# A change to a kernel

A Trainium2 kernel in raw Bass. Each change is traced through the code before it is run; then its result is given, and at the end why.

## The inputs

From the reference program:

~~~python
D_MODEL = 1024
BATCH = 1
SEQ = 128
DEPTH = 2
DEC_BATCH = 1
DEC_SEQ = 128
PAST_LEN = 128
GRID_W = 64
D_CONV = 512
N_HEADS = 8
HEAD_DIM = 64
V_DIM = 2 * HEAD_DIM
ATTN_W = N_HEADS * V_DIM
AXIS_DIM = HEAD_DIM // 2
ROPE_BASE = 10000.0
Q_BLOCK = 128
D_FF = 2816
N_EXPERTS = 8
TOP_K = 2
D_FF_EXPERT = 1408
N_DENSE = (DEPTH + 1) // 2
N_MOE = DEPTH // 2
ALPHA = (2 * DEPTH) ** 0.25
BETA = (8 * DEPTH) ** -0.25
LN_EPS = 1e-5
D_IN = 3 * D_CONV + 3 * ATTN_W + 2 * D_MODEL
IN_SPLITS = [D_CONV, 2 * D_CONV, 3 * D_CONV, 3 * D_CONV + ATTN_W, 3 * D_CONV + 2 * ATTN_W,
             3 * D_CONV + 3 * ATTN_W, 3 * D_CONV + 3 * ATTN_W + D_MODEL]
kernel_name = 'hybrid_diffusion_conv_diffattn_step'
_drawn_inputs = setup_inputs
def setup_inputs(seed: int = 0) -> dict:
    key = jax.random.key(seed)
    ks = iter(jax.random.split(key, 40))
    def nrm(shape, scale):
        return jax.random.normal(next(ks), shape, jnp.float32) * scale
    d = D_MODEL
    return {
        'x_prompt': nrm((BATCH, SEQ, d), 1.0),
        'x_sample': nrm((DEC_BATCH, DEC_SEQ, d), 1.0),
        'cache_k': nrm((DEC_BATCH, DEPTH, N_HEADS, PAST_LEN, V_DIM), 1.0),
        'cache_v': nrm((DEC_BATCH, DEPTH, N_HEADS, PAST_LEN, V_DIM), 1.0),
        'c': nrm((DEC_BATCH, d), 1.0),
        'c_ctx': nrm((d,), 1.0),
        'ln_in_g': 1.0 + nrm((d,), 0.02),
        'ln_in_b': nrm((d,), 0.02),
        'ada_w': nrm((DEPTH, d, 6 * d), 0.5 * d ** -0.5),
        'ada_b': nrm((DEPTH, 6 * d), 0.02),
        'w_in': nrm((DEPTH, d, D_IN), d ** -0.5),
        'conv_w': nrm((DEPTH, 3, D_CONV), 0.5),
        'conv_b': nrm((DEPTH, D_CONV), 0.02),
        'w_conv_out': nrm((DEPTH, D_CONV, d), D_CONV ** -0.5),
        'lam_q1': nrm((DEPTH, HEAD_DIM), 0.1),
        'lam_k1': nrm((DEPTH, HEAD_DIM), 0.1),
        'lam_q2': nrm((DEPTH, HEAD_DIM), 0.1),
        'lam_k2': nrm((DEPTH, HEAD_DIM), 0.1),
        'subln_g': 1.0 + nrm((DEPTH, V_DIM), 0.02),
        'w_attn_out': nrm((DEPTH, ATTN_W, d), ATTN_W ** -0.5),
        'w_out': nrm((DEPTH, d, d), BETA * d ** -0.5),
        'ln1_g': 1.0 + nrm((DEPTH, d), 0.02),
        'ln1_b': nrm((DEPTH, d), 0.02),
        'ln2_g': 1.0 + nrm((DEPTH, d), 0.02),
        'ln2_b': nrm((DEPTH, d), 0.02),
        'ffn_w_gate': nrm((N_DENSE, d, D_FF), d ** -0.5),
        'ffn_w_up': nrm((N_DENSE, d, D_FF), d ** -0.5),
        'ffn_w_down': nrm((N_DENSE, D_FF, d), BETA * D_FF ** -0.5),
        'moe_router': nrm((N_MOE, d, N_EXPERTS), d ** -0.5),
        'moe_w_gate': nrm((N_MOE, N_EXPERTS, d, D_FF_EXPERT), d ** -0.5),
        'moe_w_up': nrm((N_MOE, N_EXPERTS, d, D_FF_EXPERT), d ** -0.5),
        'moe_w_down': nrm((N_MOE, N_EXPERTS, D_FF_EXPERT, d), BETA * D_FF_EXPERT ** -0.5),
    }
def setup_inputs(seed=0):
    import zlib
    import numpy as np
    out = dict(_drawn_inputs(seed))
    spreads = {}
    factors = {'ln_in_b': 2.677,
     'conv_b': 31.312,
     'lam_q1': 7.013,
     'lam_k1': 8.0,
     'lam_q2': 6.765,
     'lam_k2': 8.0,
     'subln_g': 39.687,
     'ln_in_g': 2.774}
    for name, (base, spread) in spreads.items():
        noise = np.random.default_rng([zlib.crc32(name.encode()), seed]).standard_normal(out[name].shape)
        drawn = base * np.exp(spread * noise) if base else spread * noise
        out[name] = __import__('jax').numpy.asarray(drawn.astype(out[name].dtype))
    for name, factor in factors.items():
        out[name] = (out[name] * factor).astype(out[name].dtype)
    return out
~~~

## The kernel

This version passes the check below. Parts that the changes do not touch are left out, as marked.

~~~python
import math
from contextlib import ExitStack
import concourse.bass as bass
from concourse import mybir
F32 = mybir.dt.float32
F32R = mybir.dt.float32r
ALU = mybir.AluOpType
ACT = mybir.ActivationFunctionType
AX_X = mybir.AxisListType.X
P = 128
D = 1024
KD = D // P
T = 128
G = 2
DEPTH = 2
# ... lines 16 to 24 left out
COL = 512
D_IN = 6656
IN_BLOCKS = D_IN // COL
ADA_BLOCKS = 6 * D // COL
QUAD = 4
QUADS = DEPTH * ADA_BLOCKS // QUAD
WIDE = (COL, COL, FF - 2 * COL)
ALPHA = (2 * DEPTH) ** 0.25
EPS = 1e-5
SCALE = HD ** -0.5
SLOTS = 3
# ... lines 36 to 43 left out
B_GB, B_GC, B_U, B_Q, B_K, B_V, B_GCONV, B_GATTN = 0, 1, 2, 3, 5, 7, 9, 11
V_CW, V_CB, V_SG, V_LAYER = 0, 12, 16, 17
V_LN = V_CW + V_LAYER * DEPTH
N_VEC = 5 * DEPTH + 8 + 1
def program(nc, a, out):
    with ExitStack() as ctx:
        def sb(name, shape, dt=F32):
            return ctx.enter_context(nc.sbuf_tensor(name, shape, dt))
        def sem(name):
            return ctx.enter_context(nc.semaphore(name))
# ... lines 54 to 56 left out
        xT_hi = sb("xT_hi", [P, KD, G, T], F32R)
        xT_lo = sb("xT_lo", [P, KD, G, T], F32R)
        hT_hi = sb("hT_hi", [P, KF, G, T], F32R)
        hT_lo = sb("hT_lo", [P, KF, G, T], F32R)
        work = sb("work", [P, IN_BLOCKS, G * COL])
        x = sb("x", [P, G, D])
# ... lines 63 to 65 left out
        ident = sb("ident", [P, P])
        ada_rows = sb("ada_rows", [P, 2, COL])
        pick = sb("pick", [P, G * QUAD])
        cond = sb("cond", [P, G, KD])
        cond_st = sb("cond_st", [P, KD, 32 + G * (QUAD - 1)])
        adaT = sb("adaT", [P, DEPTH, 6, KD, G])
        modA = sb("modA", [P, 2 * DEPTH, KD, G])
        modB = sb("modB", [P, 2 * DEPTH, KD, G])
# ... lines 74 to 85 left out
        sublng = sb("sublng", [P, DEPTH])
# ... lines 87 to 90 left out
        r_raw = sb("r_raw", [P, KD, NE])
        r_hi = sb("r_hi", [P, KD, 66], F32R)
        r_lo = sb("r_lo", [P, KD, 66], F32R)
        iota = sb("iota", [P, NE])
        rt = sb("rt", [P, 8, G, NE])
        rs = sb("rs", [P, 8, G])
        one_hot = sb("one_hot", [P, G, NE])
        before = sb("before", [P, P])
        all_ones = sb("all_ones", [P, P])
        over = sb("over", [P, 5, NE])
        wide = sb("wide", [P, 3, 2 * NE])
        row_f = sb("row_f", [P, 2, G])
        row_no = sb("row_no", [P, 2, G], mybir.dt.uint32)
        plan_f = sb("plan_f", [P, 8])
        plan = sb("plan", [P, 8], mybir.dt.int32)
        pad = sb("pad", [P, G, T + 2])
        cv = sb("cv", [P, G, T])
# ... lines 108 to 113 stand in the diff
        modulated = flat[:, B_Q * 1024:(B_Q + 2) * 1024].rearrange("p (g k t) -> p g k t", g=G, k=KD)
        gate_bc = [[flat[:, b * 1024:(b + 1) * 1024] for b in bs] for bs in ((B_K, B_K + 1), (B_U, B_GATTN + 1))]
        h = flat[:, B_GCONV * 1024:B_GCONV * 1024 + G * FF].rearrange("p (g f) -> p g f", g=G)
        tokens = flat[:, B_K * 1024:(B_K + 2) * 1024].rearrange("p (g d) -> p g d", g=G)
        logits = flat[0:NE, B_GCONV * 1024 + FF + G * T:B_GCONV * 1024 + FF + 2 * G * T]
        x_slot, y_slot = tokens[:, 0, :], tokens[:, 1, :]
        best_y = [flat[:, b * 1024:(b + 2) * 1024].rearrange("p (g d) -> p g d", g=G) for b in (B_Q, B_GCONV)]
        att = flat[:, B_GATTN * 1024:(B_GATTN + 2) * 1024]
        e_buf = att[:, 0:1024].rearrange("p (b s k) -> p b s k", b=2, s=2)
        p_buf = att[:, 1024:1536].rearrange("p (b k) -> p b k", b=2)
        pT_buf = att[:, 1536:2048].rearrange("p (b k) -> p b k", b=2)
        vec_rows, bias_rows, c_rows = (flat[:, 12288 + i * P:12288 + (i + 1) * P] for i in range(3))
        ln_gb = [flat[:, b * 1024:(b + 2) * 1024].rearrange("p (w d) -> p w d", w=2) for b in (B_GCONV, 0, 0, 0, 0)]
        rope_t = flat[:, B_U * 1024:(B_U + 1) * 1024]
        sq = lamv[:, 0:2, :].rearrange("p a d -> p (a d)")
        def blk(b, g):
            return work[:, b, g * COL:(g + 1) * COL]
# ... lines 131 to 148 left out
        raw_in = [[sem(f"raw_in{i}_{u}") for u in range(2)] for i in range(SLOTS)]
        hi_done = sem("hi_done")
        lo_done = sem("lo_done")
        parts_free = sem("parts_free")
        in_out0 = sem("in_out0")
        in_out1 = sem("in_out1")
        ld_vec, ld_x, ld_small, ld_lam = sem("ld_vec"), sem("ld_x"), sem("ld_small"), sem("ld_lam")
        ld_c, ld_cache, ld_ln = sem("ld_c"), sem("ld_cache"), sem("ld_ln")
        stored, kv_kept = sem("stored"), sem("kv_kept")
        ident_ok, const_ok = sem("ident_ok"), sem("const_ok")
        pool_s, dve_s, act_s = sem("pool_s"), sem("dve_s"), sem("act_s")
        c_zero, c_t, silu_ok, cond_zero, ada_sum, ada_out = (
            sem(n) for n in ("c_zero", "c_t", "silu_ok", "cond_zero", "ada_sum", "ada_out"))
        vec_t, vec_ok = sem("vec_t"), sem("vec_ok")
        stats_ok, std_ok, nmr_ok, xhat_ok, x_ok = (sem(n) for n in ("stats_ok", "std_ok", "nmr_ok", "xhat_ok", "x_ok"))
        group_out = sem("group_out")
        ada_cols, ada_kept, coef_ok = sem("ada_cols"), sem("ada_kept"), sem("coef_ok")
        xhat_t, mod_act, mod_dve, mod_hi, mod_ok = (sem(n) for n in ("xhat_t", "mod_act", "mod_dve", "mod_hi", "mod_ok"))
        gcu_ok, conv_t, conv_f, conv_hi, conv_ok = (
            sem(n) for n in ("gcu_ok", "conv_t", "conv_f", "conv_hi", "conv_ok"))
        conv_out = sem("conv_out")
        lam_dot, lam_exp, roped = sem("lam_dot"), sem("lam_exp"), sem("roped")
        j_qk, j_qkT, j_s, j_max, j_exp, j_p, j_pT, j_pTc, j_o, j_oc, j_sq = (
            sem(n) for n in ("j_qk", "j_qkT", "j_s", "j_max", "j_exp", "j_p", "j_pT", "j_pTc", "j_o", "j_oc", "j_sq"))
# ... lines 173 to 179 stand in the diff
        y_ok, y_sent, y_kept, y_gated = (sem(n) for n in ("y_ok", "y_sent", "y_kept", "y_gated"))
        y_in = [[sem(f"y_in{i}_{g}") for g in range(G)] for i in range(2)]
        r_zero, r_parts, r_mm, r_row, r_col, r_max, r_exp = (
            sem(n) for n in ("r_zero", "r_parts", "r_mm", "r_row", "r_col", "r_max", "r_exp"))
        Q_LAYER = (IN_BLOCKS + 5) // SLOTS
        Q_EXPERT = PER_EXPERT // SLOTS
        turn0 = [0, Q_LAYER + DENSE_PARTS * Q_EXPERT]
        N_FIXED = (turn0[1] + Q_LAYER) * SLOTS
        TICKS = PARTS * IN_BLOCKS
        STEP0 = 2 * PARTS + 2
        LATE_GATE = 9
        GCU_AT = PARTS * LATE_GATE
        CONV_AT = [GCU_AT + 1 + 3 * c for c in range(KC)]
        def job_at(tick, behind):
# ... lines 194 to 213 left out
        for l in range(DEPTH):
# ... lines 215 to 224 left out
        RAW0 = DEPTH * ADA_BLOCKS // SLOTS
# ... lines 226 to 231 left out
        FULL = (COL, 4)
        KINDS = [(n, 4) for n in WIDE for _ in range(2)] + [(COL, k1 - k0) for k0, k1 in DOWN]
        def cut(kind, unit):
            n, chunks = kind
# ... lines 236 to 245 left out
        def _(sp):
            def free(i):
                if i >= 2 * SLOTS:
                    kind, n, half = stream[i - 2 * SLOTS]
                    if kind == "ada":
# ... lines 251 to 258 left out
            def rows(w, half, k0, k1):
                return w[k0 * P:k1 * P, half * COL:(half + 1) * COL].rearrange("(k p) n -> p k n", p=P), k1 - k0, COL
            def expert_part(j, half, wg, wu, wd):
                if j < 2 * CHUNKS:
                    return columns((wg, wu)[j % 2], half, j // 2 * COL, WIDE[j // 2])
                return rows(wd, half, *DOWN[j - 2 * CHUNKS])
            def source(kind, n, half):
                if kind == "ada":
                    return columns(a["ada_w"][n // ADA_BLOCKS], half, n % ADA_BLOCKS * COL, COL)
                l = int(n >= turn0[1] * SLOTS)
                r = n - turn0[l] * SLOTS
                if r < IN_BLOCKS:
                    return columns(a["w_in"][l], half, ORDER_IN[r] * COL, COL)
# ... lines 272 to 290 left out
            for i, (kind, n, half) in enumerate(stream):
                free(i)
                r, part, _ = seat(i)
                fill(r, part, *source(kind, n, half))
# ... lines 295 to 318 left out
        def _(pool):
# ... lines 320 to 326 left out
            then(pool.memset(ident[:, :], 0.0))
            then(pool.affine_select(out=ident[:, :], in_=ident[:, :], compare_op=ALU.not_equal, fill=1.0, base=0,
# ... lines 329 to 340 left out
            pool.dma_start(bias_rows[0:DEPTH * 6 * KD, :], a["ada_b"].rearrange("l (n p) -> (l n) p", p=P)).then_inc(ld_vec, 16)
            for l in range(DEPTH):
# ... lines 343 to 347 left out
            for n, (g, b) in enumerate(((a["ln_in_g"], a["ln_in_b"]), (a["ln1_g"][0], a["ln1_b"][0]),
                                        (a["ln2_g"][0], a["ln2_b"][0]), (a["ln1_g"][1], a["ln1_b"][1]))):
                vec(V_LN + n * 16, g, KD)
                vec(V_LN + n * 16 + KD, b, KD)
# ... lines 352 to 360 left out
            def rests(q, s, kind=FULL):
                pool.wait_ge(lo_done, q * (PARTS * SLOTS) + PARTS * s)
                for unit in range(PARTS):
                    at, n = cut(kind, unit)
# ... lines 365 to 370 left out
            def load_ln(n):
                g, b = [(a["ln_in_g"], a["ln_in_b"]), (a["ln1_g"][0], a["ln1_b"][0]), (a["ln2_g"][0], a["ln2_b"][0]),
                        (a["ln1_g"][1], a["ln1_b"][1]), (a["ln2_g"][1], a["ln2_b"][1])][n]
                pool.dma_start(ln_gb[n][:, 0, :], g.unsqueeze(0).to_broadcast([P, D])).then_inc(ld_ln, 16)
                pool.dma_start(ln_gb[n][:, 1, :], b.unsqueeze(0).to_broadcast([P, D])).then_inc(ld_ln, 16)
# ... lines 376 to 382 left out
            for l in range(DEPTH):
                if l:
                    pool.wait_ge(j_sq, JOBS * l)
                for i, name in enumerate(("lam_q1", "lam_k1", "lam_q2", "lam_k2")):
                    pool.dma_start(lamv[:, i, :], a[name][l].unsqueeze(0).to_broadcast([P, HD])).then_inc(ld_lam, 16)
                pool.wait_ge(in_out0, IN_BLOCKS * l + 1)
                if l == 0:
                    load_ln(0)
                pool.dma_start(cache[:, 0], a["cache_k"][0, l].rearrange("h t d -> t h d")).then_inc(ld_cache, 16)
                pool.dma_start(cache[:, 1], a["cache_v"][0, l].rearrange("h t d -> t h d")).then_inc(ld_cache, 16)
                make_x(2 * l)
                pool.wait_ge(in_out0, IN_BLOCKS * l + 6)
                for i, (b0, o) in enumerate(((B_K, out[2]), (B_V, out[3]))):
                    for half in range(2):
                        pool.dma_start(o[0, l, 4 * half:4 * half + 4].rearrange("h t d -> t h d"),
# ... lines 398 to 403 stand in the diff
                    make_x(1)
                    load_ln(2)
                    then(pool.memset(x_slot, 0.0))
                    for i in range(PASSES + 1):
                        pool.dma_start(x_rows[i * P:(i + 1) * P, :], x_slot).then_inc(rows_zero, 16)
                    for p in range(NE, PASSES):
                        pool.dma_start(y_rows[p * P:(p + 1) * P, :], x_slot).then_inc(rows_zero, 16)
                    pool.wait_ge(rows_zero, 16 * (PASSES + 1 + PASSES - NE))
                    rests(turn0[1], 0)
            pool.wait_ge(rows_ok, 1)
            for g in range(G):
                pool.wait_ge(xt_ok, 2 * g + 2)
                for i in range(2):
                    pool.indirect_dma_start(x_rows, bass.IndirectOffsetOnAxis(ap=row_no[:, i, g:g + 1], axis=0),
# ... lines 418 to 425 left out
            for g in range(G):
                pool.wait_ge(x_ok, 2 * DEPTH + g + 1)
                pool.dma_start(out[g][0], x[:, g, :]).then_inc(stored, 16)
            pool.wait_ge(stored, 16 * G)
            pool.wait_ge(kv_kept, 64 * DEPTH)
        @block.scalar
        def _(act):
# ... lines 433 to 437 left out
            def hi(q, s, units=range(PARTS), kind=FULL):
                for unit in units:
                    at, n = cut(kind, unit)
# ... lines 441 to 445 left out
                    nc.scalar.activation(w_hi[:, unit, 0:n], raw[:, r, at:at + n], ACT.Copy).then_inc(hi_done, 1)
# ... lines 447 to 449 left out
            def ln_scale(n, g):
                act.wait_ge(nmr_ok, G * n + g + 1)
                if n % 2 == 1:
                    act.wait_ge(kv_kept, 64 * (n // 2 + 1))
                nc.scalar.activation(xhat[:, g, :], x[:, g, :], ACT.Identity, bias=nmr[:, g:g + 1], scale=rstd[:, g:g + 1])\
                    .then_inc(xhat_ok, 1)
            def modulate(n, g):
# ... lines 457 to 463 left out
                nc.scalar.activation(xT_hi[:, :, g, :], modulated[:, g, :, :], ACT.Copy).then_inc(mod_hi, 1)
            def to_next(n, q):
                hi(q, 0, (0, 1))
                ln_std(n, 0)
                ln_scale(n, 0)
                hi(q, 0, (2,))
                act.wait_ge(coef_ok, n + 1)
                modulate(n, 0)
                hi(q, 0, (3,))
                ln_std(n, 1)
                ln_scale(n, 1)
                modulate(n, 1)
            def ada_copy(i):
                act.wait_ge(ada_sum, 2 * QUAD * (i + 1))
# ... lines 478 to 488 stand in the diff
                    ahead = j < PER_EXPERT - 1 or not last
                    if ahead:
                        hi(nq, ns, (0, 1), n)
                    if j in (2, 4, 6):
                        c = j // 2 - 1
                        k0, k1 = DOWN[c]
                        act.wait_ge(hT_t, ec * CHUNKS + (c + 1))
                        for g in range(G):
                            ins = nc.scalar.activation(hT_hi[:, k0:k1, g, :],
                                                       bank[2 + g][:, 0:(k1 - k0) * T].rearrange("p (k t) -> p k t", t=T),
                                                       ACT.Copy)
                        ins.then_inc(hT_hi_ok, 1)
                    if ahead:
                        hi(nq, ns, (2, 3), n)
                    if j in (0, 2, 4):
                        n = WIDE[j // 2]
                        multiplied(act, q + j // SLOTS, j % SLOTS)
                        for g in range(G):
                            ins = nc.scalar.activation(h[:, g, j // 2 * COL:j // 2 * COL + n], bank[g][:, 0:n], ACT.Silu)
                        ins.then_inc(g_silu, 1)
            def gathered(p):
                for i in range(2):
                    act.wait_ge(gx_t, p + 1)
                    nc.scalar.activation(xT_hi[:, 4 * i:4 * i + 4, 0, :], four(bank[i]), ACT.Copy).then_inc(gx_hi, 1)
            def one_pass(q, p, last):
                for j in range(PER_EXPERT):
                    nq, ns, n = q + (j + 1) // SLOTS, (j + 1) % SLOTS, (KINDS + [FULL])[j + 1]
                    ahead = j < PER_EXPERT - 1 or not last
                    if j in (3, 5, 7):
# ... lines 518 to 520 left out
                        nc.scalar.activation(hT_hi[:, k0:k1, 0, :], bank[4 + c % 2][:, 0:(k1 - k0) * T].rearrange("p (k t) -> p k t", t=T),
                                             ACT.Copy).then_inc(hT_hi_ok, 1)
# ... lines 523 to 526 left out
                    if j == 8:
                        act.wait_ge(y_sent, p * 16 + 16)
                        multiplied(act, q + j // SLOTS, j % SLOTS, 1)
                        nc.scalar.activation(y_slot[:, 0:COL], bank[6][:, :], ACT.Copy).then_inc(y_ok, 1)
                    if ahead:
                        hi(nq, ns, (2, 3), n)
                    if j == 8:
                        multiplied(act, q + j // SLOTS, j % SLOTS)
                        nc.scalar.activation(y_slot[:, COL:2 * COL], bank[7][:, :], ACT.Copy).then_inc(y_ok, 1)
                    if j in (0, 2, 4):
                        c, n = j // 2, WIDE[j // 2]
                        multiplied(act, q + j // SLOTS, j % SLOTS)
                        nc.scalar.activation(h[:, 0, c * COL:c * COL + n], bank[c % 2][:, 0:n], ACT.Silu).then_inc(g_silu, 1)
            act.wait_ge(c_zero, 1)
            act.dma_start(c_rows[0:KD, :], a["c_ctx"].rearrange("(n p) -> n p", p=P)).then_inc(ld_c, 16)
            act.dma_start(c_rows[KD:2 * KD, :], a["c"][0].rearrange("(n p) -> n p", p=P)).then_inc(ld_c, 16)
            act.wait_ge(c_t, 1)
            nc.scalar.activation(cond[:, :, :], bank[7][:, 0:2 * KD].rearrange("p (g k) -> p g k", g=G), ACT.Silu).then_inc(silu_ok, 1)
# ... lines 545 to 547 left out
            nc.scalar.activation(cond_st[:, :, at:at + G], cond[:, :, :].rearrange("p g k -> p k g"), ACT.Copy).then_inc(silu_ok, 1)
# ... lines 549 to 556 left out
            nc.scalar.activation(r_hi[:, :, 0:NE], r_raw[:, :, :], ACT.Copy).then_inc(r_parts, 1)
            for l in range(DEPTH):
# ... lines 559 to 564 left out
                def evacuated(pos):
                    b, banks = ORDER_IN[pos], in_banks(pos)
                    multiplied(act, *slot(l, pos))
                    if b < B_GCONV:
                        if b == B_V:
                            act.wait_ge(x_ok, 2 * l + 1)
                        nc.scalar.activation(blk(b, 0), banks[0][:, :], ACT.Copy).then_inc(in_out0, 1)
# ... lines 572 to 574 left out
                def conv_part(c):
                    act.wait_ge(conv_f, KC * l + c + 1)
                    nc.scalar.activation(hT_hi[:, c, :, :], conv_res(c), ACT.Copy).then_inc(conv_hi, 1)
                def qk_kept(j):
# ... lines 579 to 582 left out
                    nc.scalar.activation(qkT[:, j % 2, 0:n], bank[QK][:, 0:n], ACT.Copy).then_inc(j_qkT, 1)
# ... lines 584 to 602 left out
                def heads_turned(some):
                    for i in some:
                        act.wait_ge(oT_t, 4 * l + i + 1)
                        k0 = 4 - 4 * (i // 2)
                        nc.scalar.activation(hT_hi[:, k0:k0 + 4, i % 2, :], four(bank[i]), ACT.Copy,
                                             scale=sublng[:, l:l + 1]).then_inc(oT_hi, 1)
                def merged_turned(l, some):
                    for i in some:
                        act.wait_ge(m_t, 4 * l + i + 1)
                        nc.scalar.activation(xT_hi[:, 4 * (i // 2):4 * (i // 2) + 4, i % 2, :], four(bank[i]), ACT.Copy)\
# ... lines 613 to 625 left out
                    if job_at(tick, 1) is not None:
                        exponentials(job_at(tick, 1))
                    if job_at(tick, 5) is not None:
                        squares(job_at(tick, 5))
                    if tick == STEP0 + 2 * JOBS:
                        evacuated(LATE_GATE)
                    if conv_at(tick - 2) is not None:
                        conv_part(conv_at(tick - 2))
                    if tick == STEP0 + 2 * JOBS + 4:
                        for half in range(2):
                            heads_std(half)
                q0 = turn0[l] + IN_BLOCKS // SLOTS
                hi(q0, 2, (0, 1))
                heads_turned((0, 1))
# ... lines 640 to 654 stand in the diff
                    for e in range(DENSE_PARTS):
                        expert(q0 + e * Q_EXPERT, e, e + 1 == DENSE_PARTS)
                    nc.scalar.activation(sd[:, G:G + 1], eps_c[:, 0:1], ACT.Sqrt)
                    to_next(2, turn0[1])
                else:
                    act.wait_ge(r_max, 1)
                    for g in range(G):
                        ins = nc.scalar.activation(rt[:, 1, g, :], rt[:, 0, g, :], ACT.Exp, bias=rs[:, 0, g:g + 1],
                                                   accum_out=rs[:, 1, g:g + 1])
                    ins.then_inc(r_exp, 1)
                    for i in range(4):
                        act.wait_ge(xt_t, i + 1)
                        nc.scalar.activation(tokens[:, i // 2, i % 2 * COL:(i % 2 + 1) * COL], bank[4 + i][:, :], ACT.Copy)\
                            .then_inc(xt_ok, 1)
# ... lines 669 to 675 left out
                    for g in range(G):
                        act.wait_ge(y_in[0][g], 16)
                        nc.scalar.activation(best_y[0][:, g, :], best_y[0][:, g, :], ACT.Copy, scale=rs[:, 3, g:g + 1]).then_inc(y_gated, 1)
# ... lines 679 to 682 left out
        def _(dve):
# ... lines 684 to 689 left out
            def lo(q, s, units=range(PARTS), kind=FULL):
                for unit in units:
                    at, n = cut(kind, unit)
# ... lines 693 to 697 left out
            def statistics(g):
                for half in range(2):
                    ins = V.bn_stats(st[:, g, half, :], x[:, g, half * COL:(half + 1) * COL])
# ... lines 701 to 708 left out
                dve.wait_ge(lo_done, q * (PARTS * SLOTS) + (PARTS * s + PARTS))
            def layer_norm(n):
                for g in range(G):
                    statistics(g)
                for g in range(G):
                    scales(n, g)
            def modulate(n, g):
                dve.wait_ge(xhat_t, G * n + g + 1)
                for k in range(4, KD):
                    ins = V.tensor_scalar(modulated[:, g, k, :], bank[4 * g + 1][:, (k - 4) * T:(k - 3) * T],
                                          modA[:, n, k, g:g + 1], modB[:, n, k, g:g + 1], ALU.mult, ALU.add)
                ins.then_inc(mod_dve, 1)
            def modulated_rests(n, g):
                dve.wait_ge(mod_hi, G * n + g + 1)
# ... lines 723 to 729 stand in the diff
                def add(g):
                    then(V.scalar_tensor_tensor(out=x[:, g, :], in0=x[:, g, :], scalar=ALPHA, in1=gate_bc[n % 2][g],
                                                op0=ALU.mult, op1=ALU.add))
                dve.wait_ge(group_out, 2 * n + 1)
                gated(0, 0)
                dve.wait_ge(group_out, 2 * n + 2)
                then(gated(0, 1))
                dve.wait_ge(x_ok, n + 1)
                add(0)
                statistics(0)
                multiplied(dve, q, 2, 1)
                gated(1, 0)
                scales(n + 1, 0)
                multiplied(dve, q, 2)
# ... lines 744 to 751 left out
            def expert(q, ec, last):
                for j in range(PER_EXPERT):
# ... lines 754 to 768 left out
                    if j in (1, 3, 5):
# ... lines 770 to 772 left out
                        for g in range(G):
                            hc = h[:, g, c * COL:c * COL + n]
                            ins = V.tensor_tensor(hc, hc, bank[2 + g][:, 0:n], ALU.mult)
                        ins.then_inc(h_ok, 1)
            def route():
                E = lambda i: rt[:, i, :, :]
                B = lambda i: rs[:, i, :].unsqueeze(2).to_broadcast([P, G, NE])
# ... lines 780 to 788 left out
                far = iota[:, :].unsqueeze(1).to_broadcast([P, G, NE])
# ... lines 790 to 805 left out
            def places():
# ... lines 807 to 819 left out
                then(V.tensor_tensor(E(3), E(3), off.unsqueeze(1).to_broadcast([P, G, NE]), ALU.mult))
                then(V.scalar_tensor_tensor(out=E(3), in0=iota[:, :].unsqueeze(1).to_broadcast([P, G, NE]), scalar=float(P), in1=E(3),
# ... lines 822 to 843 left out
            def one_pass(q, p, last):
                for j in range(PER_EXPERT):
# ... lines 846 to 848 left out
                        c = (j - 3) // 2
                        k0, k1 = DOWN[c]
                        dve.wait_ge(hT_hi_ok, (p + DENSE_PARTS) * CHUNKS + (c + 1))
                        V.tensor_tensor(hT_lo[:, k0:k1, 0, :], bank[4 + c % 2][:, 0:(k1 - k0) * T].rearrange("p (k t) -> p k t", t=T),
                                        hT_hi[:, k0:k1, 0, :].bitcast(F32), ALU.subtract).then_inc(hT_ok, 1)
                    if ahead:
                        lo(nq, ns, (0, 1), n)
                    if j == 7 and not last:
                        gathered(p + 1)
                    if ahead:
                        lo(nq, ns, (2, 3), n)
                    if j in (1, 3, 5):
                        c, n = j // 2, WIDE[j // 2]
                        multiplied(dve, q + j // SLOTS, j % SLOTS)
                        dve.wait_ge(g_silu, (p + DENSE_PARTS) * CHUNKS + (c + 1))
# ... lines 864 to 870 stand in the diff
                    dve.wait_ge(y_gated, g + 1)
                    then(V.scalar_tensor_tensor(out=best_y[0][:, g, :], in0=best_y[1][:, g, :], scalar=rs[:, 4, g:g + 1],
                                                in1=best_y[0][:, g, :], op0=ALU.mult, op1=ALU.add))
                    then(V.tensor_tensor(gate_bc[n % 2][g], gate_bc[n % 2][g], best_y[0][:, g, :], ALU.mult))
                    then(V.scalar_tensor_tensor(out=x[:, g, :], in0=x[:, g, :], scalar=ALPHA, in1=gate_bc[n % 2][g],
                                                op0=ALU.mult, op1=ALU.add))
                    statistics(g)
                    scales(n + 1, g)
            def rotated(b):
                v = blk(b, 1).rearrange("p (m c h i) -> p m c h i", c=2, h=2, i=16)
                x1, x2 = v[:, :, :, 0, :], v[:, :, :, 1, :]
                t4 = [rope_t[:, i * 256:(i + 1) * 256].rearrange("p (m c i) -> p m c i", c=2, i=16) for i in range(4)]
                cos = rope[:, 0, :].rearrange("p (c i) -> p c i", c=2).unsqueeze(1).to_broadcast([P, 8, 2, 16])
                sin = rope[:, 1, :].rearrange("p (c i) -> p c i", c=2).unsqueeze(1).to_broadcast([P, 8, 2, 16])
                return x1, x2, t4, cos, sin
# ... lines 886 to 899 left out
            def ada_keep(i, cols):
                v = 2 * (i % 3)
                bias = biasT[:, 16 * i:16 * (i + 1)].rearrange("p (b c) -> p b c", b=QUAD).unsqueeze(3).to_broadcast([P, QUAD, 4, G])
                then(V.tensor_tensor(adaT[:, i // 3, v:v + 2, :, :].rearrange("p v (h c) g -> p (v h) c g", h=2),
                                     cols.rearrange("p (c b g) -> p b c g", b=QUAD, g=G), bias, ALU.add))
# ... lines 905 to 912 left out
            def coefficients(n):
                l, i, ln = n // 2, n % 2, V_LN + n * 2 * KD
                ln_g = vecT[:, ln:ln + KD].unsqueeze(2).to_broadcast([P, KD, G])
                ln_b = vecT[:, ln + KD:ln + 2 * KD].unsqueeze(2).to_broadcast([P, KD, G])
                V.scalar_tensor_tensor(out=modA[:, n], in0=adaT[:, l, 3 * i + 1], scalar=1.0, in1=ln_g, op0=ALU.add, op1=ALU.mult)
                then(V.scalar_tensor_tensor(out=modB[:, n], in0=adaT[:, l, 3 * i + 1], scalar=1.0, in1=ln_b, op0=ALU.add,
                                            op1=ALU.mult))
                then(V.tensor_tensor(modB[:, n], modB[:, n], adaT[:, l, 3 * i], ALU.add))
                dve.sem_inc(coef_ok, 1)
            coefficients(0)
            for l in range(DEPTH):
                q0 = turn0[l]
                if l == 0:
# ... lines 926 to 929 left out
                    for i in range(DEPTH):
# ... lines 931 to 968 left out
                def heads_scaled(half):
# ... lines 970 to 973 left out
                    V.tensor_tensor(o, o, ors[:, at].unsqueeze(2).to_broadcast([P, 8, VD]), ALU.mult).then_inc(on_ok, 1)
# ... lines 975 to 1095 left out
            dve.wait_ge(ld_ln, 32 * (2 * DEPTH + 1))
            for g in range(G):
                dve.wait_ge(xhat_ok, G * 2 * DEPTH + g + 1)
                then(V.tensor_tensor(x[:, g, :], xhat[:, g, :], ln_gb[2 * DEPTH][:, 0, :], ALU.mult))
                V.tensor_tensor(x[:, g, :], x[:, g, :], ln_gb[2 * DEPTH][:, 1, :], ALU.add).then_inc(x_ok, 1)
        @block.tensor
        def _(pe):
# ... lines 1103 to 1110 left out
            def first_block(q, outs, n, norm):
                for g, o in enumerate(outs):
                    pe.wait_ge(mod_ok, G * norm + g + 1)
                    for unit in range(PARTS):
# ... lines 1115 to 1118 left out
                        for k in range(2):
                            kk = 2 * unit + k
                            ins = mm3(o, xT_hi[:, kk, g, :], xT_lo[:, kk, g, :], part(w_hi, unit, k, n),
                                      part(w_lo, unit, k, n), kk == 0, kk == KD - 1)
                        if g == G - 1:
                            ins.then_inc(parts_free, 1)
            def columns(q, s, units, outs, n):
                for unit in units:
                    unit_ready(q, s, unit)
                    for k in range(2):
                        kk = 2 * unit + k
                        for g, o in enumerate(outs):
                            ins = mm3(o, xT_hi[:, kk, g, :], xT_lo[:, kk, g, :], part(w_hi, unit, k, n),
                                      part(w_lo, unit, k, n), kk == 0, kk == KD - 1)
                    ins.then_inc(parts_free, 1)
            def rows(q, s, outs, lhs_hi, lhs_lo, k0, k1, start, stop):
                first = cut((1, k1 - k0), 0)[1]
                for unit in range(PARTS):
                    unit_ready(q, s, unit)
                    c0, c1 = (k0, k0 + first) if unit % 2 == 0 else (k0 + first, k1)
                    for k in range(c0, c1):
                        for g, o in enumerate(outs):
                            ins = mm3(o[unit // 2][:, :], lhs_hi[:, k, g, :], lhs_lo[:, k, g, :],
                                      part(w_hi, unit, k - c0, COL), part(w_lo, unit, k - c0, COL),
# ... lines 1143 to 1148 left out
            def rows_by_group(q, s, lhs_hi, lhs_lo, k0, k1):
                first = cut((1, k1 - k0), 0)[1]
                for g in range(G):
                    for unit in range(PARTS):
# ... lines 1153 to 1155 left out
                        for k in range(c0, c1):
                            ins = mm3(ACC[g][unit // 2][:, :], lhs_hi[:, k, g, :], lhs_lo[:, k, g, :],
                                      part(w_hi, unit, k - c0, COL), part(w_lo, unit, k - c0, COL), False, k == k1 - 1)
                        if g == G - 1:
                            ins.then_inc(parts_free, 1)
                        elif unit % 2 == 1:
                            ins.then_inc(group_out, 1)
            def transpose_xhat(n, g):
                pe.wait_ge(xhat_ok, G * n + g + 1)
                for k in range(KD):
                    ins = pe.transpose(bank[4 * g + k // 4][:, (k % 4) * T:(k % 4 + 1) * T],
                                       xhat[:, g, k * P:(k + 1) * P], ident[:, :])
                ins.then_inc(xhat_t, 1)
            idle_hi, idle_lo = (w[:, :, :].rearrange("p k e -> p (k e)") for w in (r_hi, r_lo))
# ... lines 1170 to 1183 stand in the diff
                    pe.wait_ge(h_ok, ec * CHUNKS + (c + 1))
                    for g in range(G):
                        for k in range(k0, k1):
                            ins = pe.transpose(bank[2 + g][:, (k - k0) * T:(k - k0 + 1) * T], h[:, g, k * P:(k + 1) * P],
                                               ident[:, :])
                    ins.then_inc(hT_t, 1)
                for j in range(2 * CHUNKS):
                    jq, js, c = q + j // SLOTS, j % SLOTS, j // 2
                    n = WIDE[c]
                    if j % 2 == 0:
                        if c:
                            pe.wait_ge(g_silu, ec * CHUNKS + c)
                        outs = [bank[g][:, 0:n] for g in range(G)]
                        if j == 0 and norm is not None:
# ... lines 1198 to 1218 left out
            def gather(p):
                pe.wait_ge(x_in, p * 16 + 16)
                for k in range(KD):
                    ins = pe.transpose(bank[k // 4][:, (k % 4) * T:(k % 4 + 1) * T], x_slot[:, k * P:(k + 1) * P], ident[:, :])
                ins.then_inc(gx_t, 1)
            def one_pass(q, p, first, last):
                hc = (p + DENSE_PARTS) * CHUNKS
                def transpose_h(c):
                    k0, k1 = DOWN[c]
                    pe.wait_ge(h_ok, hc + (c + 1))
                    for k in range(k0, k1):
                        ins = pe.transpose(bank[4 + c % 2][:, (k - k0) * T:(k - k0 + 1) * T], h[:, 0, k * P:(k + 1) * P], ident[:, :])
# ... lines 1231 to 1259 left out
            pe.transpose(bank[7][:, 0:P], c_rows, ident[:, :]).then_inc(c_t, 1)
            pe.wait_ge(silu_ok, 2)
            def ada_half(h):
# ... lines 1263 to 1268 left out
                for j in range(4):
                    c0 = 2 * seat_half * UNIT + j * COL
                    ins = pe.matmul(bank[ADA][32 * j:32 * j + 32, :], cond_st[:, 4 * half + j, at:at + 32], raw[:, r, c0:c0 + COL],
                                    start=v == 0 and half == 0, stop=v == QUAD - 1 and half == 1)
                ins.then_inc(ada_sum, 1)
            def ada_turn(i, cols):
                pe.wait_ge(ada_out, i + 1)
                n = G * QUAD
                for c in range(4):
                    ins = pe.matmul(cols[:, c * n:(c + 1) * n], ada_rows[:, i % 2, c * P:(c + 1) * P], pick[:, :], start=True, stop=True)
# ... lines 1279 to 1282 left out
            pe.transpose(bank[6][:, 0:P], vec_rows, ident[:, :])
            pe.transpose(bank[6][:, P:2 * P], bias_rows, ident[:, :]).then_inc(vec_t, 1)
# ... lines 1285 to 1289 left out
            for l in range(DEPTH):
# ... lines 1291 to 1295 left out
                def conv_transposes(c):
# ... lines 1297 to 1301 left out
                    for i, b in enumerate((B_GB, B_GC)):
                        for g in range(G):
                            ins = pe.transpose(bank[ADA][:, (2 * i + g) * T:(2 * i + g + 1) * T],
                                               work[:, b, g * COL + c * P:g * COL + (c + 1) * P], ident[:, :])
                    ins.then_inc(conv_t, 1)
                def qk_turned(j):
# ... lines 1308 to 1316 left out
                    pe.transpose(o[:, 0:T], head(B_Q, j), ident[:, :])
                    ins = pe.transpose(o[:, T:2 * T], head(B_K, j), ident[:, :])
                    if keys(j) > T:
                        ins = pe.transpose(o[:, 2 * T:3 * T], cache[:, 0, head_of(j), :], ident[:, :])
# ... lines 1321 to 1328 left out
                def p_turned(j):
# ... lines 1330 to 1332 left out
                    for k in range(keys(j) // T):
                        ins = pe.transpose(bank[PO][:, k * T:(k + 1) * T], p_buf[:, j % 2, k * T:(k + 1) * T], ident[:, :])
# ... lines 1335 to 1345 left out
                for pos in range(IN_BLOCKS):
# ... lines 1347 to 1351 left out
                    if pos == 0:
                        first_block(turn0[l], outs, COL, 2 * l)
                        continue
                    for unit in range(PARTS):
# ... lines 1356 to 1366 left out
                        columns(*slot(l, pos), (unit,), outs, COL)
                        if job_at(tick, 0) is not None:
                            if quad_turned(l, tick) is not None:
                                pe.wait_ge(ada_kept, quad_turned(l, tick) + 1)
                            scored(job_at(tick, 0))
                        if half_at(l, tick) is not None:
                            ada_half(half_at(l, tick))
                        if conv_at(tick) is not None:
                            conv_transposes(conv_at(tick))
                q0 = turn0[l] + IN_BLOCKS // SLOTS
                def turn_heads(some):
                    for i in some:
                        pe.wait_ge(on_ok, 2 * l + i // 2 + 1)
                        for k in range(4):
                            ins = pe.transpose(bank[i][:, k * T:(k + 1) * T], head(B_Q, 4 * i + k), ident[:, :])
                        ins.then_inc(oT_t, 1)
# ... lines 1383 to 1389 stand in the diff
                        ins.then_inc(m_t, 1)
                pe.wait_ge(in_out0, IN_BLOCKS * (l + 1) - 1)
                pe.wait_ge(in_out1, IN_BLOCKS * (l + 1) - 1)
                pe.wait_ge(conv_ok, KC * (l + 1))
                pe.wait_ge(j_oc, JOBS * (l + 1))
                for unit in rows(q0, 1, ACC, hT_hi, hT_lo, 0, 4, True, True):
                    if unit == 1:
                        pe.wait_ge(in_out0, IN_BLOCKS * (l + 1))
                        pe.wait_ge(in_out1, IN_BLOCKS * (l + 1))
                        turn_heads((0, 1))
                turn_heads((2, 3))
                pe.wait_ge(oT_ok, 4 * l + 2)
                pe.wait_ge(conv_out, 2 * l + 1)
                for unit in rows(q0, 2, ACC, hT_hi, hT_lo, 4, 8, True, False):
# ... lines 1404 to 1410 stand in the diff
                pe.wait_ge(m_ok, 4 * l + 2)
                for unit in rows(q0 + 1, 1, ACC, xT_hi, xT_lo, 0, 4, True, False):
# ... lines 1413 to 1422 stand in the diff
                idle_products(IDLE_BEHIND)
                if l:
                    transpose_xhat(2 * l + 1, 1)
                if l == 0:
                    for e in range(DENSE_PARTS):
                        expert(q0 + e * Q_EXPERT, e, e == 0, e == DENSE_PARTS - 1, None if e else 1)
                else:
                    pe.wait_ge(r_parts, 2)
                    pe.wait_ge(mod_ok, G * 4)
                    for k in range(KD):
                        x_hi, x_lo = (w[:, k, :, :].rearrange("p g t -> p (g t)") for w in (xT_hi, xT_lo))
                        pe.matmul(bank[2][0:66, 0:G * T], r_hi[:, k, :], x_hi, start=k == 0, stop=False)
                        pe.matmul(bank[2][0:66, 0:G * T], r_lo[:, k, :], x_hi, start=False, stop=False)
                        ins = pe.matmul(bank[2][0:66, 0:G * T], r_hi[:, k, :], x_lo, start=False, stop=k == KD - 1)
                    ins.then_inc(r_mm, 1)
                    pe.wait_ge(r_row, 1)
                    for g in range(G):
                        ins = pe.matmul(bank[3][:, g * NE:(g + 1) * NE], logits[:, g * T:(g + 1) * T], ident[0:NE, 0:NE],
                                        start=True, stop=True)
                    ins.then_inc(r_col, 1)
                    for g in range(G):
                        for k in range(KD):
                            ins = pe.transpose(bank[4 + 2 * g + k // 4][:, (k % 4) * T:(k % 4 + 1) * T], modulated[:, g, k, :],
                                               ident[:, :])
# ... lines 1447 to 1465 left out
_OUTS = [(1, T, D), (1, T, D), (1, DEPTH, HEADS, T, VD), (1, DEPTH, HEADS, T, VD)]
def rope_table():
# ... lines 1468 to 1471 left out
    col = np.tile(np.arange(64, dtype=f), T // 64)[:, None] * inv
    ang = np.concatenate([row, col], axis=1).astype(np.float64)
    return np.stack([np.cos(ang), np.sin(ang)], axis=1).astype(f)
def kernel(**inputs):
# ... lines 1476 to 1480 left out
    for name, value in [(n, inputs[n]) for n in _INS] + [("rope", rope_table())]:
        v = np.ascontiguousarray(value)
        arrays[f"in_{name}"] = v
        args[name] = nc.dram_tensor(f"in_{name}", v.shape, mybir.dt.from_np(v.dtype), kind="ExternalInput").ap()
    outs = [nc.dram_tensor(f"out_{i}", s, F32, kind="ExternalOutput").ap() for i, s in enumerate(_OUTS)]
# ... lines 1486 to 1488 left out
~~~

## The check

Each version is built for the chip and then run in the instruction-level simulator with its race detector on. The run must end, and the outputs must be finite and agree with the reference within bounds. A version can fail by a data race, a semaphore race, a deadlock, NaN or inf, wrong values, a read of memory that it has not written, or a refusal by the build. The simulator fills memory that was never written with NaN and refuses most reads of bytes that still belong to an earlier tile.

## Change 1, to the kernel above

~~~diff
--- before.py
+++ after.py
@@ -108,6 +108,7 @@
         qkT = sb("qkT", [P, 2, 3 * T])
         bank = [ctx.enter_context(nc.psum_tensor(f"bank{i}", [P, COL], F32)) for i in range(8)]
         x_rows = nc.dram_tensor("x_rows", [(PASSES + 1) * P, D], F32, kind="Internal").ap()
+        gate_rows = nc.dram_tensor("gate_rows", [2 * DEPTH, G, D], F32, kind="Internal").ap()
         y_rows = nc.dram_tensor("y_rows", [PASSES * P, D], F32, kind="Internal").ap()
         flat = work[:, :, :].rearrange("p b n -> p (b n)")
         xhat = flat[:, B_V * 1024:(B_V + 2) * 1024].rearrange("p (g d) -> p g d", g=G)
@@ -173,7 +174,7 @@
         j_s0 = sem("j_s0")
         osd_ok, on_ok, oT_t, oT_hi, oT_ok = (sem(n) for n in ("osd_ok", "on_ok", "oT_t", "oT_hi", "oT_ok"))
         merged, m_t, m_hi, m_ok = (sem(n) for n in ("merged", "m_t", "m_hi", "m_ok"))
-        bc_mm, bc_ok = sem("bc_mm"), sem("bc_ok")
+        gate_t, gate_row, gate_kept, gate_in = sem("gate_t"), sem("gate_row"), sem("gate_kept"), sem("gate_in")
         g_silu, h_ok, hT_t, hT_hi_ok, hT_ok = (sem(n) for n in ("g_silu", "h_ok", "hT_t", "hT_hi_ok", "hT_ok"))
         xt_t, xt_ok, mask_ok, pos_mm, plan_ok, rows_ok = (sem(n) for n in ("xt_t", "xt_ok", "mask_ok", "pos_mm", "plan_ok", "rows_ok"))
         rows_zero, x_sent, x_in, gx_t, gx_hi, gx_ok = (sem(n) for n in ("rows_zero", "x_sent", "x_in", "gx_t", "gx_hi", "gx_ok"))
@@ -398,6 +399,15 @@
                                        blk(b0 + half, 0).rearrange("p (h d) -> p h d", h=4)).then_inc(kv_kept, 16)
                 pool.wait_ge(conv_t, KC * (l + 1))
                 load_ln(2 * l + 1)
+                for n in (2 * l, 2 * l + 1):
+                    pool.wait_ge(gate_row, n + 1)
+                    if n == 2 * l:
+                        pool.wait_ge(kv_kept, 64 * (l + 1))
+                    pool.dma_start(gate_rows[n].rearrange("g (k d) -> k g d", d=P),
+                                   ada_rows[0:KD, n % 2, 0:G * P].rearrange("k (g d) -> k g d", d=P)).then_inc(gate_kept, 16)
+                    pool.wait_ge(gate_kept, 16 * (n + 1))
+                    for g in range(G):
+                        pool.dma_start(gate_bc[n % 2][g], gate_rows[n, g:g + 1, :].to_broadcast([P, D])).then_inc(gate_in, 16)
                 rests(turn0[l] + Q_LAYER, 0)
                 if l == 0:
                     pool.wait_ge(h_ok, 1)
@@ -478,11 +488,9 @@
                 if i >= 2:
                     act.wait_ge(ada_kept, i - 1)
                 nc.scalar.activation(ada_rows[:, i % 2, :], bank[ADA][:, :], ACT.Copy).then_inc(ada_out, 1)
-            def gate_broadcast(n):
-                for i in range(4):
-                    act.wait_ge(bc_mm, 4 * n + i + 1)
-                    nc.scalar.activation(gate_bc[n % 2][i // 2][:, (i % 2) * COL:(i % 2 + 1) * COL], bank[i][:, :], ACT.Copy)\
-                        .then_inc(bc_ok, 1)
+            def gate_in_rows(n):
+                act.wait_ge(gate_t, n + 1)
+                nc.scalar.activation(ada_rows[0:KD, n % 2, 0:G * P], bank[0][0:KD, 0:G * P], ACT.Copy).then_inc(gate_row, 1)
             def expert(q, ec, last):
                 for j in range(PER_EXPERT):
                     nq, ns, n = q + (j + 1) // SLOTS, (j + 1) % SLOTS, (KINDS + [FULL])[j + 1]
@@ -640,15 +648,14 @@
                 hi(q0, 2, (2, 3))
                 heads_turned((2, 3))
                 hi(q0 + 1, 0)
-                act.wait_ge(kv_kept, 64 * (l + 1))
-                gate_broadcast(2 * l)
+                gate_in_rows(2 * l)
                 hi(q0 + 1, 1, (0, 1, 2))
                 merged_turned(l, (0, 1))
                 hi(q0 + 1, 1, (3,))
                 hi(q0 + 1, 2, (0, 1))
                 merged_turned(l, (2, 3))
                 hi(q0 + 1, 2, (2, 3))
-                gate_broadcast(2 * l + 1)
+                gate_in_rows(2 * l + 1)
                 q0 += 2
                 to_next(2 * l + 1, q0)
                 if l == 0:
@@ -723,7 +730,7 @@
                 V.tensor_tensor(xT_lo[:, :, g, :], modulated[:, g, :, :], xT_hi[:, :, g, :].bitcast(F32), ALU.subtract)\
                     .then_inc(mod_ok, 1)
             def residual_norm(n, q):
-                dve.wait_ge(bc_ok, 4 * (n + 1))
+                dve.wait_ge(gate_in, 16 * G * (n + 1))
                 def gated(g, half):
                     bc = gate_bc[n % 2][g][:, half * COL:(half + 1) * COL]
                     return V.tensor_tensor(bc, bank[4 + 2 * g + half][:, :], bc, ALU.mult)
@@ -864,7 +871,7 @@
                         hc = h[:, 0, c * COL:c * COL + n]
                         V.tensor_tensor(hc, hc, bank[2 + c % 2][:, 0:n], ALU.mult).then_inc(h_ok, 1)
             def expert_residual_norm(n):
-                dve.wait_ge(bc_ok, 4 * (n + 1))
+                dve.wait_ge(gate_in, 16 * G * (n + 1))
                 dve.wait_ge(x_ok, n + 1)
                 for g in range(G):
                     dve.wait_ge(y_in[1][g], 16)
@@ -1170,14 +1177,12 @@
             def idle_products(n):
                 for i in range(n):
                     pe.matmul(bank[2][:, :], idle_lo[:, 0:P], idle_hi[:, 0:COL], start=i == 0, stop=i == n - 1)
-            def gate_broadcast(n):
+            def gate_turned(n):
                 pe.wait_ge(ada_kept, (4, 4, 6, 6)[n])
-                for i in range(4):
-                    for k in range(4):
-                        col = adaT[:, n // 2, 2 + 3 * (n % 2), 4 * (i % 2) + k, i // 2:i // 2 + 1]
-                        ins = pe.matmul(bank[i][:, k * P:(k + 1) * P], col.to_broadcast([P, T]), ident[:, :],
-                                        start=True, stop=True)
-                    ins.then_inc(bc_mm, 1)
+                for g in range(G):
+                    ins = pe.matmul(bank[0][0:KD, g * P:(g + 1) * P], adaT[:, n // 2, 2 + 3 * (n % 2), :, g], ident[:, :],
+                                    start=True, stop=True)
+                ins.then_inc(gate_t, 1)
             def expert(q, ec, start, last, norm):
                 def transpose_h(c):
                     k0, k1 = DOWN[c]
@@ -1383,7 +1388,8 @@
                 def turn_merged(some):
                     for i in some:
                         pe.wait_ge(merged, 2 * l + i // 2 + 1)
-                        pe.wait_ge(bc_ok, 8 * l + i + 1)
+                        if i == 0:
+                            pe.wait_ge(gate_row, 2 * l + 1)
                         for k in range(4):
                             ins = pe.transpose(bank[i][:, k * T:(k + 1) * T],
                                                work[:, B_GCONV + i // 2, (i % 2) * COL + k * P:(i % 2) * COL + (k + 1) * P], ident[:, :])
@@ -1404,7 +1410,7 @@
                     if unit == 1:
                         pe.wait_ge(conv_out, 2 * l + 2)
                 pe.wait_ge(oT_ok, 4 * l + 4)
-                gate_broadcast(2 * l)
+                gate_turned(2 * l)
                 for unit in rows(q0 + 1, 0, ACC, hT_hi, hT_lo, 0, 4, False, True):
                     if unit == 2:
                         turn_merged((0, 1))
@@ -1413,10 +1419,10 @@
                     if unit == 1:
                         turn_merged((2, 3))
                 pe.wait_ge(m_ok, 4 * l + 4)
-                gate_broadcast(2 * l + 1)
+                gate_turned(2 * l + 1)
                 rows_by_group(q0 + 1, 2, xT_hi, xT_lo, 4, 8)
                 q0 += 2
-                pe.wait_ge(bc_ok, 4 * (2 * l + 2))
+                pe.wait_ge(gate_row, 2 * l + 2)
                 pe.wait_ge(r_parts, 2)
                 idle_products(IDLE_BEFORE)
                 transpose_xhat(2 * l + 1, 0)
~~~

### Trace

1. Hunks in order.
   - Adds DRAM `gate_rows` [4, 2, 1024].
   - `bc_mm`, `bc_ok` become `gate_t`, `gate_row`, `gate_kept`, `gate_in`.
   - Pool, per layer: for n = 2l and 2l+1, one DMA `ada_rows` -> `gate_rows[n]`, then two broadcast DMAs into `gate_bc[n % 2]`.
   - ScalarE: four bank copies become one copy of `bank[0][0:8, 0:256]` into `ada_rows[0:8, n % 2, 0:256]`. Its `kv_kept` wait is removed.
   - VectorE: both residual functions wait `gate_in` at `16 * G * (n + 1)`.
   - TensorE: 16 broadcast matmuls become two into bank 0. `turn_merged` waits `gate_row` only for i = 0. The wait before `idle_products` becomes `gate_row` 2l+2.

2. Values and shapes. The stationary operand `adaT[:, n // 2, 2 + 3 * (n % 2), :, g]` is [128, 8] with step 2, and the moving operand is `ident` [128, 128]. `lhsT.T @ rhs` gives [8, 128], where row k, column d holds adaT[d, k, g]. Group g lands in columns g*128 onwards, so 256 fp32 fit bank 0. ScalarE copies partitions 0..7. The DMA target `g (k d) -> k g d` puts row k, group g at g*1024 + k*128 + d, which is feature k*128+d. Broadcasting row g gives the old layout of `gate_bc`. Both sides of each DMA have matching shapes, and the SBUF side steps partitions only in dim 0. The values are right.

3. Bank 0, l = 0. Can `gate_turned(0)` overwrite a turned head? `pe.wait_ge(oT_ok, 4 * l + 4)` comes before it, so all four head turns have been consumed. `turn_merged` i = 0 waits `gate_row` 1, after ScalarE's read. Banks 1..3 are no longer touched by the gate, and the same `oT_ok` wait freed them. `gate_turned(1)` follows `m_ok` 4, which frees all four merged turns. `transpose_xhat(1, 0)` writes banks 0 and 1 after `gate_row` 2. `idle_products` writes bank 2 after `m_ok` 4. For l = 1 the thresholds are 8, 3, 8 and 4, with the same cover.

4. `ada_rows`. It has two slots, also used by `ada_copy(i)` with i % 2. Is a turn still reading slot 0 or 1 when the gate rows are written? `gate_turned` waits `ada_kept` at 4, 4, 6, 6, and ScalarE follows `gate_t`, so earlier `ada_turn` reads are finished. Could a later `ada_copy(4)` overwrite slot 0 while the n = 0 DMA reads it? The exact ticks are left out. The threshold of 4 for layer 0 and 6 for layer 1 fits copies 4 and 5 in layer 1. By then Pool has waited `gate_kept` 16 before issuing its broadcasts, VectorE has waited on those, and `to_next` depends on VectorE's statistics. This holds at the printed level.

5. The DRAM bounce. The broadcasts read `gate_rows[n]`, written by the DMA before them. The Trainium skill, in "DMA: Bandwidth & Descriptors", says a dependent DMA needs the first one's completion semaphore. `pool.wait_ge(gate_kept, 16 * (n + 1))` supplies 16, 32, 48, 64, and each further DMA on it is issued only after the previous count was seen. Clean.

6. Removed `kv_kept` wait on ScalarE. It guarded blocks 5 and 6, read by the cache output DMAs. Pool now waits `64 * (l + 1)` before writing `gate_bc[0]`. ScalarE's `xhat` write into blocks 7 and 8 keeps its own wait, as `ln_scale` has it for odd n. Layer 1's evacuation follows that one. TensorE's reads of the K heads ended before `j_oc` was waited and before `gate_t`.

7. `gate_bc[1]` is blocks 2 and 12. Pool writes it after `gate_row` 2l+2, which follows `m_ok` 4l+4 and so both `merged` counts: the merge inputs have been read. `h` covers 9216..12031 and block 12 starts at 12288, so there is no overlap. `x_slot` (block 5) is cleared only after `h_ok` 1, past residual 0.

8. Deadlock. Pool now blocks on `gate_row` 2l+2 before `rests(turn0[l] + Q_LAYER, 0)`. That row needs TensorE through q0+1, s = 1 and ScalarE up to `gate_in_rows(2l+1)`. The `hi` parts for turn0+6, s = 0 are made by `to_next`, issued after `gate_in_rows(2l+1)`, so Pool's part could not be needed earlier. No cycle shows.

9. The semaphore `gate_in`. For l = 0 Pool issues two broadcasts for n = 0 (+32 in all) and later two for n = 1 (+32 more), all on one semaphore. VectorE in `residual_norm(0)` waits 32. Does Pool see the n = 0 broadcasts finished before issuing those of n = 1? Between them stand `pool.wait_ge(gate_row, 2)` and `pool.wait_ge(gate_kept, 32)`. Neither counts a broadcast, and Pool nowhere waits `gate_in` in the printed lines.

10. Is VectorE's wait for 32 ordered before the n = 1 broadcasts by another route? `gate_row` 2 comes from ScalarE after `gate_t` 2, from TensorE after `m_ok` 4, from VectorE's work on the merged turns. The `gate_in` wait opens `residual_norm(0)`, whose input is the product after `m_ok`. `gate_in_rows(1)` sits before `to_next(1, q0)`, so ScalarE does not depend on the residual. The issue of the n = 1 broadcasts is therefore unordered with VectorE's wait for 32.

11. Consequence. With n = 0 at, say, 28 of 32, four engine completions of n = 1 raise it to 32, and VectorE multiplies a `gate_bc[0]` that has not fully landed. The same skill page warns of two in-flight DMAs sharing a semaphore and says nothing orders DMAs across the 16 engines. Layer 1 repeats it: the wait for 96 against increments of n = 3. The wait for 64 is safe from n = 2, since layer 1 starts after residual 1.

12. Comparison inside the code: `y_in` has one semaphore per buffer and group, and `raw_in` one per slot and half. `gate_in` is shared by two targets without a wait between. In ordinary timing n = 0 lands long before n = 1 is issued, so values would probably come out right; only a check of ordering exposes it.

13. Ranking: layout, banks, `ada_rows`, the DRAM bounce and Pool's position all close. The fault met first is the wait on `gate_in` for 32, which increments of either pair of broadcasts can meet. The forecast is a semaphore race report; the remaining chance of a pass rests on the detector treating the well-separated same-queue DMAs as ordered.

Verdict before the run: it fails with a semaphore race (chance of passing: 25 in 100).

### Result

The version passed the check.

## Why change 1 passed

A near version was refused by the build:

~~~text
AssertionError: matmul: the stationary operand (lhsT) lowers to [[192, 128], [1, 2], [2, 8]], which must be a [K, M] pattern with exactly one free dimension (got 3 dims including the partition dim); slice or rearrange lhsT so its free dims merge (the compiler back end: "RHS AP can only have one free dimension")
  line 1489, in kernel: program(nc, args, outs)
  line 1107, in program: @block.tensor
  line 1410, in _: gate_turned(2 * l)
  line 1182, in gate_turned: pe.matmul(bank[0][0:G * KD, 0:P], cols, ident[:, :], start=True, stop=True).then_inc(gate_t, 1)
~~~

From that version to this one:

~~~diff
--- before.py
+++ after.py
@@ -404,5 +404,6 @@
                     if n == 2 * l:
                         pool.wait_ge(kv_kept, 64 * (l + 1))
-                    pool.dma_start(gate_rows[n].rearrange("g (k d) -> (g k) d", d=P), ada_rows[0:G * KD, n % 2, 0:P]).then_inc(gate_kept, 16)
+                    pool.dma_start(gate_rows[n].rearrange("g (k d) -> k g d", d=P),
+                                   ada_rows[0:KD, n % 2, 0:G * P].rearrange("k (g d) -> k g d", d=P)).then_inc(gate_kept, 16)
                     pool.wait_ge(gate_kept, 16 * (n + 1))
                     for g in range(G):
@@ -490,5 +491,5 @@
             def gate_in_rows(n):
                 act.wait_ge(gate_t, n + 1)
-                nc.scalar.activation(ada_rows[0:G * KD, n % 2, 0:P], bank[0][0:G * KD, 0:P], ACT.Copy).then_inc(gate_row, 1)
+                nc.scalar.activation(ada_rows[0:KD, n % 2, 0:G * P], bank[0][0:KD, 0:G * P], ACT.Copy).then_inc(gate_row, 1)
             def expert(q, ec, last):
                 for j in range(PER_EXPERT):
@@ -1179,6 +1180,8 @@
             def gate_turned(n):
                 pe.wait_ge(ada_kept, (4, 4, 6, 6)[n])
-                cols = adaT[:, n // 2, 2 + 3 * (n % 2), :, :].rearrange("p k g -> p g k")
-                pe.matmul(bank[0][0:G * KD, 0:P], cols, ident[:, :], start=True, stop=True).then_inc(gate_t, 1)
+                for g in range(G):
+                    ins = pe.matmul(bank[0][0:KD, g * P:(g + 1) * P], adaT[:, n // 2, 2 + 3 * (n % 2), :, g], ident[:, :],
+                                    start=True, stop=True)
+                ins.then_inc(gate_t, 1)
             def expert(q, ec, start, last, norm):
                 def transpose_h(c):
~~~

The easiest place to break was the transpose of the gate columns. The builder's message states the rule: a stationary operand must be "a [K, M] pattern with exactly one free dimension". The near version passed both groups at once through `rearrange("p k g -> p g k")`, which lowered to `[[192, 128], [1, 2], [2, 8]]`, two free dimensions that do not merge. This version takes `adaT[:, n // 2, 2 + 3 * (n % 2), :, g]` in a loop over `g`, so only the [2, 8] dimension remains. Each result is [8, 128] at `g * P`. The second `start=True` clears bits, not data, and nothing accumulates there. The ScalarE copy and the DMA to `gate_rows` were reshaped to match.

The shared semaphore `gate_in` is the other risk. Between the broadcasts of n = 0 and those of n = 1, Pool runs the next `gate_rows` DMA and `pool.wait_ge(gate_kept, 16 * (n + 1))`. The Trainium skill, in "DMA: Bandwidth & Descriptors", says that on SWDGE all 16 engines post the +1, and that this write lands only after every earlier write from that engine. So `gate_kept` at 32 likely implies that `gate_in` already holds 32. The pass does not name this chain, and it settles nothing about the chip.

The trace in hindsight. Step 9 went wrong: "Neither counts a broadcast". It assumed that a semaphore covers only its own DMA. `gate_kept` 32 is posted by a later DMA on the same Pool queue, by all 16 engines, each with a strongly ordered write behind that engine's share of the n = 0 broadcasts. The printed order showed this: two `gate_in` DMAs, then the `gate_kept` DMA, then its wait, then the next `gate_in` DMAs.

Step 11 falls with it. A count of 28 of 32 cannot be topped up by n = 1, because those broadcasts are not yet issued. Its quoted warning concerns two DMAs in flight together, and the wait keeps the pairs apart. The same chain covers the wait for 96 in layer 1. Step 12 repeats the error in "without a wait between": the `gate_kept` wait stands between the two pairs, so there is nothing left for a check of ordering to expose. Step 13's forecast of a semaphore race rests on the same point. Step 10 is right that VectorE's wait is not ordered before the n = 1 issue, but that order is not needed.

Step 2 found the single [2, 8] free dimension but left unsaid that one free dimension is a legality rule.

To carry over. When successive Pool-issued DMAs share a semaphore, check whether a wait on a later Pool DMA's full count already proves the earlier ones landed. When columns of a tile become a matmul's stationary operand, check that its free dimensions merge into one.
